# A change to a kernel

A Trainium2 kernel in Tile. Each change is traced through the code before it is run; then its result is given, and at the end why.

## The inputs

From the reference program:

~~~python
D_MODEL = 1024
BATCH = 1
SEQ = 512
DEPTH = 2
CTX_LEN = 256
GRID_W = 64
Q_BLOCK = 128
ROPE_BASE = 10000.0
HEAD_DIM = 64
N_BRANCH = 4
BRANCH_W = D_MODEL // N_BRANCH
MLA_HEADS = 4
MLA_Q_LORA = D_MODEL // 4
MLA_KV_LORA = D_MODEL // 8
MLA_NOPE = 64
MLA_ROPE = 32
MLA_V = 64
MLA_SCALE = (MLA_NOPE + MLA_ROPE) ** -0.5
RWKV_HEADS = 4
RWKV_N = 64
RWKV_DECAY_LORA = 64
RWKV_AAA_LORA = 64
RWKV_GN_EPS = 64e-5
RWKV_DECAY_SCALE = math.exp(-0.5)
RWKV_SPLITS = (BRANCH_W, BRANCH_W, BRANCH_W,
               RWKV_DECAY_LORA, RWKV_DECAY_LORA, RWKV_AAA_LORA, RWKV_AAA_LORA)
RWKV_SHIFT_W = sum(RWKV_SPLITS)
GQA_Q_HEADS = 4
GQA_KV_HEADS = 2
GQA_SCALE = HEAD_DIM ** -0.5
DIFF_HEADS = 4
DIFF_D = 32
DIFF_V = 64
DIFF_SCALE = DIFF_D ** -0.5
ALPHA = (2 * DEPTH) ** 0.25
BETA = (8 * DEPTH) ** -0.25
IN_W = sum(IN_SPLITS)
kernel_name = "hybrid_mla_rwkv7_gqa_diffattn_dit"
~~~

The reference program's inputs, by name, type and shape:

~~~text
x: float32 [1, 512, 1024]
c: float32 [1, 1024]
ctx: float32 [1, 256, 1024]
c_ctx: float32 [1024]
ada_w: float32 [2, 1024, 3072]
ada_b: float32 [2, 3072]
in_w: float32 [2, 1024, 7840]
mla_q_norm: float32 [2, 256]
mla_w_uq: float32 [2, 256, 384]
mla_kv_norm: float32 [2, 128]
mla_w_ukv: float32 [2, 128, 512]
rwkv_mu: float32 [2, 2, 1024]
rwkv_w0: float32 [2, 2, 256]
rwkv_w_up: float32 [2, 2, 64, 256]
rwkv_a0: float32 [2, 2, 256]
rwkv_a_up: float32 [2, 2, 64, 256]
rwkv_k_k: float32 [2, 256]
rwkv_k_a: float32 [2, 256]
rwkv_r_k: float32 [2, 256]
rwkv_gn_w: float32 [2, 256]
rwkv_gn_b: float32 [2, 256]
gqa_q_norm: float32 [2, 64]
gqa_k_norm: float32 [2, 64]
diff_lambda: float32 [2, 4, 32]
diff_subln: float32 [2, 64]
merge_b: float32 [2, 4096]
branch_w: float32 [2, 4, 256, 1024]
out_w: float32 [2, 1024, 1024]
ln_g: float32 [2, 1024]
ln_b: float32 [2, 1024]
~~~

## The kernel

This version passes the check below. Parts that the changes do not touch are left out, as marked.

~~~python
import math
from contextlib import ExitStack
import numpy as np
import concourse.bass as bass
import concourse.tile as tile
from concourse import mybir
from concourse._compat import with_exitstack
# ... lines 8 to 13 stand in the diff
DEPTH = 2
D = 1024
CTX = 256
LAT = 512
T = CTX + LAT
NT = T // 128
NCT = CTX // 128
GRID_W = 64
MLA_SCALE = 96 ** -0.5
GQA_SCALE = 64 ** -0.5
DIFF_SCALE = 32 ** -0.5
# ... lines 25 to 30 stand in the diff
    r = lambda a, n: np.arange(a, a + n)
    b = {}
    b["q0"], b["q1"], b["kv"] = r(0, 128), r(128, 128), r(256, 128)
    b["gkv"] = np.concatenate([r(2208, 256), r(384, 32)])
    b["gq"] = r(1952, 256)
    b["dk"], b["dq"], b["dv"] = r(2976, 256), r(2720, 256), r(3232, 256)
    for h in range(2):
        for n, o in (("r", 0), ("k", 256), ("v", 512)):
            b[f"{n}{h}"] = r(672 + o + 128 * h, 128)
    b["wd"], b["ad"] = r(672 + 768, 128), r(672 + 896, 128)
    for i, o in enumerate((416, 1696, 2464, 3488)):
        b[f"og{i}"] = r(o, 256)
    for i in range(4):
        for j in range(8):
            b[f"mg{i}_{j}"] = r(3744 + 1024 * i + 128 * j, 128)
    return b
def _offsets():
# ... lines 48 to 54 stand in the diff
for _n, _w in (("ada_b", 24), ("qn", 2), ("kvn", 1), ("mup", 8), ("mun", 8), ("w0", 4), ("a0", 4),
               ("kk", 2), ("ka", 2), ("rk", 2), ("mb", 32)):
    _PP[_n] = (_o, _w)
    _o += _w
NPP = _o
# ... lines 60 to 66 left out
def _consts():
    c = {}
    row = np.repeat(np.arange(LAT // GRID_W), GRID_W).astype(np.float32)
    col = np.tile(np.arange(GRID_W), LAT // GRID_W).astype(np.float32)
    for n in (64, 32):
# ... lines 72 to 74 left out
        cs, sn = np.cos(ang.astype(np.float64)), np.sin(ang.astype(np.float64))
# ... lines 76 to 94 left out
    c["sm0"] = np.tile(sm.reshape(1, 65 * GC), (128, 1))
# ... lines 96 to 99 left out
    sel = np.zeros((128, 128)); sel[0, :64] = 1; sel[1, 64:] = 1
    c["sel"] = sel
    c["ones"] = np.ones((128, 1))
# ... lines 103 to 112 stand in the diff
            lay[n] = (g, o - start, c[n].shape[1])
            o += c[n].shape[1]
        groups[g] = (start, o - start, names)
    return lay, groups
def _prep(inp):
    g = {k: np.asarray(v) for k, v in inp.items()}
    f = {}
    f["xin"] = np.concatenate([g["ctx"][0], g["x"][0]], 0)
    f["cc"] = np.stack([g["c_ctx"], g["c"][0]], -1).reshape(8, 128, 2).transpose(1, 0, 2).reshape(128, 16)
# ... lines 122 to 136 stand in the diff
    order = [0, 2, 4, 1, 3, 5, 6, 7]
    mk = lambda i: chunk(mu[:, i], 8)[:, :, order]
    vec = {
# ... lines 140 to 152 left out
def run(gen):
    while True:
        try:
            next(gen)
        except StopIteration as e:
            return e.value
def beside(first, second, rate):
    due = 0.0
    for _ in first:
# ... lines 162 to 166 left out
class _Kernel:
    def __init__(self, ctx, tc, a, out, tap):
# ... lines 169 to 172 left out
        self.cp = pool("cst")
        self.wp = pool("w", 2)
        self.xp = pool("xh", 16)
        self.op = pool("o", 3)
# ... lines 177 to 182 stand in the diff
        k = {} if bufs is None else {"bufs": bufs}
        return pool.tile(shape, dt, tag=tag, name=f"{tag}_{self.n}", **k)
# ... lines 185 to 187 left out
    def psum(self, **tags):
        st = ExitStack()
        self.ps = {}
        for k, (banks, bufs) in tags.items():
            self.ps[k] = (banks, st.enter_context(
                self.tc.tile_pool(name=f"ps{k}{self.n}", bufs=bufs, space=bass.MemoryType.PSUM)))
        return st
    def P(self, tag):
        banks, pool = self.ps[tag]
        return self.t(pool, [128, banks, 512] if banks > 1 else [128, 512], "ps" + tag)
    def rsqrt(self, y, a, shape):
# ... lines 199 to 202 left out
        u = self.t(self.sp, shape, "rsq", bufs=4)
        for _ in range(3):
# ... lines 205 to 216 stand in the diff
        eng.tensor_tensor(out=lo[:, :n], in0=raw[:, :n], in1=hi[:, :n].bitcast(F32), op=ALU.subtract)
        return hi, lo
    def mm3(self, outs, lh, ll, rh, rl, first, last):
        for p, (w, x) in enumerate(((lh, rh), (lh, rl), (ll, rh))):
            for o, s in outs:
                self.nc.tensor.matmul(o, lhsT=w, rhs=x[:, s] if s is not None else x,
                                      start=first and p == 0, stop=last and p == 2)
    def layer_norm_stats(self, x, eps):
# ... lines 225 to 232 left out
        rs = self.t(self.sp, [128, 1], "lnrs", bufs=4)
        self.rsqrt(rs, ve, [128, 1])
        return mv[:, 0:1], rs
    def load_consts(self):
# ... lines 237 to 239 left out
        self.ident = self.c["ident"]
        cc = self.t(self.cp, [128, 8, 2], "cc")
        nc.scalar.dma_start(out=cc.rearrange("p k c -> p (k c)"), in_=self.a["cc"])
        th = self.t(self.cp, [128, 8, 2], "cth")
        nc.scalar.activation(out=th, in_=cc, func=AF.Tanh, scale=0.5)
        nc.vector.tensor_scalar(out=th, in0=th, scalar1=0.5, scalar2=0.5, op0=ALU.mult, op1=ALU.add)
        nc.vector.tensor_tensor(out=cc, in0=cc, in1=th, op=ALU.mult)
# ... lines 247 to 258 stand in the diff
        nc = self.nc
        pp = self.t(self.cp, [128, NPP], "pp", bufs=2)
        nc.scalar.dma_start(out=pp, in_=self.a["pp"][l])
        hmb = self.t(self.cp, [128, 32], "hmb", bufs=2)
        o = _PP["mb"][0]
        nc.vector.tensor_scalar(out=hmb, in0=pp[:, o:o + 32], scalar1=0.5, scalar2=None, op0=ALU.mult)
        return {k: pp[:, o:o + w] for k, (o, w) in _PP.items()}, hmb
    def load_rows(self, l, names, pool):
        a, b = _BC[names[0]][0], sum(_BC[names[-1]])
# ... lines 268 to 309 stand in the diff
        self.nc.vector.tensor_scalar(out=xn, in0=x, scalar1=m, scalar2=r, op0=ALU.subtract, op1=ALU.mult)
    def make_xhat(self, xn, ad, mp):
# ... lines 312 to 326 stand in the diff
            eng = nc.gpsimd if d % 2 else nc.vector
# ... lines 328 to 360 stand in the diff
            hi, lo = self.w_split(self.a["inw"][l][:, off + k0 * n:off + (k0 + nk) * n], nk * n)
# ... lines 362 to 370 stand in the diff
                    s = slice(t * 128, t * 128 + 128)
                    for p, (x, w) in enumerate(((self.xh, hi), (self.xh, lo), (self.xl, hi))):
                        self.nc.tensor.matmul(ps[:, j * n:j * n + n], lhsT=x[k][:, s], rhs=w,
                                              start=k == 0 and p == 0 and j == 0,
# ... lines 375 to 381 stand in the diff
        if len(shape) == 4:
            return v.rearrange("p (a b c) -> p a b c", a=shape[1], b=shape[2])
        return v if len(shape) == 2 else v.rearrange("p (a b) -> p a b", a=shape[1])
    def rope(self, x, nh, n):
# ... lines 386 to 388 left out
        S = self.c[f"S{n}"].rearrange("p (t d) -> p t d", t=4)
        for a in range(0, 4, 2):
# ... lines 391 to 393 left out
            v.tensor_tensor(out=w[..., :h], in0=xt[..., h:], in1=bro(S[..., :h]), op=ALU.mult)
            v.tensor_tensor(out=w[..., h:], in0=xt[..., :h], in1=bro(S[..., h:]), op=ALU.mult)
            self.nc.gpsimd.tensor_tensor(out=xt, in0=xt, in1=bro(C), op=ALU.mult)
# ... lines 397 to 404 stand in the diff
    @staticmethod
    def parts(toks):
        return [p for p in ([t for t in toks if t < NCT], [t for t in toks if t >= NCT]) if p]
    def operand(self, src, n, toks, kind):
        nc = self.nc
        g = {"mla": 1, "gq": 2, "gk": 2, "dq": 3, "dk": 3}[kind]
        if g > 1:
# ... lines 412 to 416 left out
            src = lambda t: dup[:, t, :m]
        n *= g
        hi = self.t(self.qp, [128, T], "qk", F32R)
        lo = self.t(self.qp, [128, T], "qk", F32R) if kind in ("mla", "gq") else hi
        r = {"mla": slice(0, n), "gq": slice(0, n), "gk": slice(64, 128), "dq": slice(32, 64), "dk": slice(64, 96)}[kind]
        for tt in self.parts(toks):
# ... lines 423 to 427 left out
    def halves(ap, like):
        return ap.rearrange("p (h c) -> p h c", h=2) if len(like.shape) == 3 else ap
# ... lines 430 to 433 left out
        ps = self.P("S")
        sp = [(ps[:, 0, :CTX], slice(0, CTX))] if ctx else \
            [(ps[:, h, :384], slice(384 * h, 384 * h + 384)) for h in range(2)]
        for i, (qt, kt, n) in enumerate(passes):
# ... lines 438 to 447 left out
    def values(self, ps, rd, tt, v2, O, col):
        nc = self.nc
        nk = NCT if tt[0] < NCT else NT
        n = len(tt) * 128
        po = self.P("O")
        for k in range(nk):
            pt = self.P("T")
            for i, e in enumerate(ps):
                nc.tensor.transpose(pt[:, i * 128:i * 128 + 128], e[:, k * 128:k * 128 + 128], self.ident)
            hi = self.t(self.ep, [128, 512], "PH", F32R, bufs=2)
            lo = self.t(self.ep, [128, 512], "PL", F32R, bufs=2)
            nc.scalar.activation(out=hi[:, :n], in_=pt[:, :n], func=AF.Copy)
            nc.vector.tensor_tensor(out=lo[:, :n], in0=pt[:, :n], in1=hi[:, :n].bitcast(F32), op=ALU.subtract)
            nc.tensor.matmul(po[:, :n], lhsT=v2(k), rhs=hi[:, :n], start=k == 0, stop=False)
            nc.tensor.matmul(po[:, :n], lhsT=v2(k), rhs=lo[:, :n], start=False, stop=k == nk - 1)
        ot = self.t(self.ep, [128, 512], "OT", bufs=1)
        nc.scalar.activation(out=ot[:, :n], in_=po[:, :n], func=AF.Copy)
        pt = self.P("T")
        for i in range(len(tt)):
            nc.tensor.transpose(pt[:, i * 128:i * 128 + 128], ot[:, i * 128:i * 128 + 128], self.ident)
        a, b = tt[0], tt[-1] + 1
        o = O[:, a:b, col:col + 64]
        nc.vector.tensor_reduce(out=o, in_=pt[:, :n].rearrange("p (t h d) -> p t d h", t=len(tt), h=2), axis=AX.X, op=ALU.add)
        nc.vector.tensor_tensor(out=o, in0=o, in1=rd.unsqueeze(2).to_broadcast([128, len(tt), 64]), op=ALU.mult)
    def soft_head(self, passes, toks, v2, O, col):
        nc = self.nc
        for tt in self.parts(toks):
# ... lines 475 to 481 left out
    def split_values(self, V2, t, src, nh, scale=None):
        nc = self.nc
        hi, lo = V2[:, t, :, :64], V2[:, t, :, 64:]
# ... lines 485 to 487 left out
        else:
            nc.scalar.activation(out=hi, in_=src, func=AF.Copy, scale=scale)
            nc.vector.scalar_tensor_tensor(out=lo, in0=src, scalar=scale, in1=hi.bitcast(F32),
# ... lines 491 to 497 stand in the diff
                                 start=i == 0, stop=i == len(sqs) - 1)
        a, b = toks[0], toks[-1] + 1
        ms = self.t(self.sp, [128, NT], "ms")
# ... lines 501 to 506 left out
    def latent(self, l, name, gain, lat, sq):
        nc = self.nc
        hi = self.t(self.qp, [128, T], "qk", F32R)
        lo = self.t(self.qp, [128, T], "qk", F32R)
        def use(ps, s):
            nc.scalar.activation(out=sq[:, s], in_=ps, func=AF.Square)
# ... lines 513 to 525 stand in the diff
                for p, (x, ww) in enumerate(((h, wh), (h, wl), (lo, wh))):
                    nc.tensor.matmul(o, lhsT=x[:, s], rhs=ww[:, ws], start=c == 0 and p == 0,
                                     stop=c == len(hl) - 1 and p == 2)
            use(t, o)
    def mla_proj(self, l, qt, kr):
        nc = self.nc
        last = l == DEPTH - 1
        toks = range(NT)
# ... lines 534 to 536 left out
        sq = self.scr([128, 2, T])
# ... lines 538 to 541 left out
        sq = self.scr([128, 2, T])
        kl = self.latent(l, "kv", self.pp["kvn"], False, sq[:, 0])
        rk = self.sum_sq([sq[:, 0]], toks, 128, 1e-6, 1.0, "rkv")
        def use(t, o):
            o = o.rearrange("p (h c) -> p h c", h=4)
            nc.scalar.activation(out=Ks[:, t, :, :64], in_=o[..., :64], func=AF.Copy, scale=rk[:, t:t + 1])
            self.split_values(V2, t, o[..., 64:], 4, rk[:, t:t + 1])
# ... lines 549 to 562 left out
        sq = self.scr([128, k, nh * 64])
# ... lines 564 to 580 left out
        toks = range(NT)
# ... lines 582 to 584 left out
        def use(t, o):
            nc.vector.tensor_copy(kr[:, t], o[:, 256:])
            nc.scalar.activation(out=Ks[:, t], in_=o[:, :128], func=AF.Copy)
            self.split_values(V2, t, o[:, 128:256].rearrange("p (h d) -> p h d", h=2), 2)
# ... lines 589 to 609 left out
        toks = range(NT)
# ... lines 611 to 619 left out
    def diff_attn(self, l, qt, O, Qs, Ks, V2):
        nc = self.nc
        toks = range(NT)
        lam_init = 0.8 - 0.6 * math.exp(-0.3 * l)
        lm = self.bc["lam"].rearrange("p (a b d) -> p a b d", a=2, b=2)
# ... lines 625 to 654 left out
        self.scale_heads(O, 4, qt, r, "sub")
    @staticmethod
    def po(t):
# ... lines 658 to 669 stand in the diff
        nc.vector.scalar_tensor_tensor(out=mid, in0=raw[:, 0:770], scalar=self.pp["mup"][:, idx:idx + 1], in1=mid,
                                       op0=ALU.mult, op1=ALU.add)
        nc.vector.scalar_tensor_tensor(out=mid, in0=raw[:, 2:772], scalar=self.pp["mun"][:, idx:idx + 1], in1=mid,
                                       op0=ALU.mult, op1=ALU.add)
        return o
    def rwkv_vectors(self, l):
        v, pp = self.nc.vector, self.pp
# ... lines 677 to 696 left out
    def rwkv(self, l, O, new, need_ctx):
        nc, v, sc, gp = self.nc, self.nc.vector, self.nc.scalar, self.nc.gpsimd
# ... lines 699 to 704 stand in the diff
        sc.activation(out=wd, in_=wd, func=AF.Tanh)
        ad = yield from self.shifted(l, "ad", 7, "ad")
        seg = ((1, 257, 0), (259, 771, 1))
        for hp in range(2):
            for n, w in self.lora.items():
                for d in range(2):
                    nc.scalar.dma_start(out=w[64 * d:64 * d + 64, d],
                                        in_=self.a[n][l][64 * d:64 * d + 64, hp * 128:hp * 128 + 128])
            k = yield from self.shifted(l, f"k{hp}", 3 * hp + 1, "k")
            r = yield from self.shifted(l, f"r{hp}", 3 * hp, "r")
# ... lines 715 to 721 stand in the diff
                nc.tensor.matmul(ps[:, 2 * t:2 * t + 2], lhsT=sq[:, self.po(t):self.po(t) + 128], rhs=c["bones"],
                                 start=True, stop=True)
            ss = self.t(self.sp, [128, 12], "kss")
# ... lines 725 to 742 stand in the diff
            env = dict(l=l, hp=hp, need_ctx=need_ctx, k=k, r=r, vv=vv, kkn=kkn, wd=wd, ad=ad, YT=YT, ks=ks,
# ... lines 744 to 747 left out
            S = {}
# ... lines 749 to 758 left out
            while gens:
# ... lines 760 to 763 left out
                        gens.remove(x)
# ... lines 765 to 776 stand in the diff
                for t in (a, a + 1):
                    nc.tensor.transpose(ps[:, (t - a) * 128:(t - a) * 128 + 128], YT[:, t * 128:t * 128 + 128], self.ident)
# ... lines 779 to 788 left out
                sq = self.t(self.rp, [128, 260], "tmp2", bufs=2)[:, :256]
# ... lines 790 to 793 left out
                rs = self.t(self.sp, [128, n], "grs")
# ... lines 795 to 801 left out
    def rwkv_prepare(self, env, d, g, st):
        nc, v, sc, gp = self.nc, self.nc.vector, self.nc.scalar, self.nc.gpsimd
        c, hp = self.c, env["hp"]
        W = 64 * GC
        off = self.po(g * W // 128) + (g * W) % 128
# ... lines 807 to 815 left out
        ps = self.P("B")
# ... lines 817 to 820 left out
        sc.activation(out=lw[:, :, inc], in_=p3(ps), func=AF.Tanh, scale=0.5, bias=self.hw0[:, col:col + 1])
        tha = tmp(64)
        sc.activation(out=tha, in_=ps[:, W:2 * W].rearrange("p (c t) -> p c t", c=GC), func=AF.Tanh, scale=0.5,
                      bias=self.ha0[:, col:col + 1])
# ... lines 825 to 830 left out
        P = self.t(self.rp, [128, GC, 65], "P", bufs=2)
        sc.activation(out=P, in_=cum, func=AF.Exp, scale=-HALF_DECAY)
        iP = tmp(64)
        sc.activation(out=iP, in_=cum[:, :, inc], func=AF.Exp, scale=HALF_DECAY)
# ... lines 835 to 838 left out
            v.tensor_tensor(out=KR[H[h], :, h, 0], in0=ch(env["kkn"])[H[h]], in1=P[H[h], :, exc], op=ALU.mult)
# ... lines 840 to 842 left out
        v.scalar_tensor_tensor(out=u, in0=tha, scalar=1.0, in1=ch(env["kkn"]), op0=ALU.add, op1=ALU.mult)
# ... lines 844 to 851 left out
                gp.tensor_tensor(out=ch(env["ks"]), in0=ch(env["ks"]), in1=kd, op=ALU.add)
            else:
                gp.tensor_copy(ch(env["ks"]), kd)
# ... lines 855 to 871 left out
        v.tensor_tensor(out=Z, in0=Z, in1=b4("eye2"), op=ALU.add)
# ... lines 873 to 899 left out
                        nc.tensor.matmul(ps[H[1 - h], i * 64:i * 64 + 64], lhsT=env["vv"][H[h], off + 64 * i:off + 64 * i + 64],
                                         rhs=self.ident[H[h], H[h]], start=True, stop=True)
# ... lines 902 to 917 left out
    def rwkv_chunks(self, env, d, g, st, S):
        nc, v, sc = self.nc, self.nc.vector, self.nc.scalar
        H = [slice(0, 64), slice(64, 128)]
        KR, G, BT, SV, AV, Z, P, end = (st[k] for k in ("KR", "G", "BT", "SV", "AV", "Z", "P", "end"))
        W = 64 * GC
# ... lines 923 to 956 left out
                env["ysum"].add(g)
# ... lines 958 to 972 stand in the diff
            lo = self.t(self.mp, [128, T], "oT", F32R, bufs=4)
            for tt in self.parts(toks):
                ps, s = self.tok_T(lambda t: O[:, t, c * 128:(c + 1) * 128], 128, tt, "A")
                nc.scalar.activation(out=h[:, s], in_=ps, func=AF.Copy)
                nc.vector.tensor_tensor(out=lo[:, s], in0=ps, in1=h[:, s].bitcast(F32), op=ALU.subtract)
# ... lines 978 to 1012 stand in the diff
        for j in range(8):
            a = self.t(self.xp, [128, T], "xh", F32R)
            b = self.t(self.xp, [128, T], "xh", F32R)
            nc.scalar.activation(out=a[:, w], in_=y[j][:, w], func=AF.Copy, scale=0.25)
            nc.vector.scalar_tensor_tensor(out=b[:, w], in0=y[j][:, w], scalar=0.25, in1=a[:, w].bitcast(F32),
                                           op0=ALU.mult, op1=ALU.subtract)
            yh.append(a)
# ... lines 1020 to 1049 stand in the diff
            nc.gpsimd.dma_start(out=x, in_=K.a["xin"][t * 128:(t + 1) * 128])
# ... lines 1051 to 1057 stand in the diff
        qt = range(NCT, NT) if last else range(NT)
        K.pp, K.hmb = vec
# ... lines 1060 to 1066 stand in the diff
            m = K.mla_proj(l, qt, kr)
            O[0] = newO()
# ... lines 1069 to 1075 left out
        for i in (0, 2, 3):
            K.tap(f"o{i}_{l}", O[i])
        if only == "attn":
# ... lines 1079 to 1096 stand in the diff
                                return
                        yield
                beside(scan(), merges((0, 2, 3)), 1.0)
                K.tap(f"o1_{l}", O[1])
# ... lines 1101 to 1120 stand in the diff
                    if last:
                        nc.sync.dma_start(out=K.out[(t - NCT) * 128:(t - NCT + 1) * 128], in_=h[t])
# ... lines 1123 to 1130 stand in the diff
    K = _Kernel(ctx, tc, a, out, tap)
# ... lines 1132 to 1144 left out
~~~

## The check

Each version is built for the chip and then run in the instruction-level simulator with its race detector on. The run must end, and the outputs must be finite and agree with the reference within bounds. A version can fail by a data race, a semaphore race, a deadlock, NaN or inf, wrong values, a read of memory that it has not written, or a refusal by the build. The simulator fills memory that was never written with NaN and refuses most reads of bytes that still belong to an earlier tile. Tile gives a tile its slot at its first write; tiles of one tag take their slots in the order in which the code first writes them, while other ready work may be reordered; a deadlock over slots is found when the kernel is built.

## Change 1, to the kernel above

~~~diff
--- before.py
+++ after.py
@@ -8,6 +8,7 @@
 F32 = mybir.dt.float32
 F32R = mybir.dt.float32r
 I32 = mybir.dt.int32
+BF16 = mybir.dt.bfloat16
 AF = mybir.ActivationFunctionType
 ALU = mybir.AluOpType
 AX = mybir.AxisListType
@@ -25,6 +26,7 @@
 HALF_DECAY = 0.5 * math.exp(-0.5)
 ALPHA = (2 * DEPTH) ** 0.25
 GN_EPS = 64e-5
+WCOLS = 1280
 NKRZ = 2
 GC = 2
 def _cols():
@@ -48,7 +50,7 @@
     off, o = {}, 0
     for n, c in _cols().items():
         off[n] = (o, len(c))
-        o += 8 * len(c)
+        o += 8 * len(c) + (256 if n[:2] == "mg" else 0)
     return off, o
 _PP = {}
 _o = 0
@@ -103,10 +105,12 @@
     return {k: v.astype(np.float32) for k, v in c.items()}
 _ROPE = ("C64", "S64", "C32", "S32")
 _ALWAYS = ("ident", "ones")
+_MASKS = ("sm0", "sm1", "eye2", "gm0", "gm1") + tuple(f"lm{d}_{l}" for d in range(2) for l in range(6))
 def _const_layout():
     lay, o = {}, 0
     c = _consts()
-    groups = {"rope": _ROPE, "always": _ALWAYS, "rwkv": tuple(n for n in c if n not in _ROPE + _ALWAYS)}
+    groups = {"rope": _ROPE, "always": _ALWAYS, "masks": _MASKS,
+              "rwkv": tuple(n for n in c if n not in _ROPE + _ALWAYS + _MASKS)}
     for g, names in groups.items():
         start = o
         for n in names:
@@ -122,15 +126,18 @@
     order = [x for j in range(8) for x in (8 + j, j)] + list(range(16, 24))
     ada = g["ada_w"].reshape(DEPTH, 4, 2, 128, 24, 128)[:, :, :, :, order].reshape(DEPTH, 4, 2, 128, 6, 512)
     f["adaw"] = ada.transpose(0, 3, 4, 1, 2, 5).reshape(DEPTH, 128, 24 * 1024)
-    cols = _cols()
-    f["inw"] = np.concatenate(
-        [g["in_w"][:, :, c].reshape(DEPTH, 8, 128, len(c)).transpose(0, 2, 1, 3).reshape(DEPTH, 128, 8 * len(c))
-         for c in cols.values()], -1)
+    brw = g["branch_w"].reshape(DEPTH, 4, 2, 128, 8, 128).transpose(0, 3, 1, 4, 2, 5).reshape(DEPTH, 128, 32, 256)
+    blocks = []
+    for n, c in _cols().items():
+        blocks.append(g["in_w"][:, :, c].reshape(DEPTH, 8, 128, len(c)).transpose(0, 2, 1, 3).reshape(DEPTH, 128, 8 * len(c)))
+        if n[:2] == "mg":
+            i, j = n[2:].split("_")
+            blocks.append(brw[:, :, int(i) * 8 + int(j)])
+    f["inw"] = np.concatenate(blocks, -1)
     f["wuq"] = g["mla_w_uq"].reshape(DEPTH, 2, 128, 384).transpose(0, 2, 1, 3).reshape(DEPTH, 128, 768)
     f["wukv"] = g["mla_w_ukv"]
     f["wup"] = g["rwkv_w_up"].reshape(DEPTH, 128, 256)
     f["aup"] = g["rwkv_a_up"].reshape(DEPTH, 128, 256)
-    f["brw"] = g["branch_w"].reshape(DEPTH, 4, 2, 128, 8, 128).transpose(0, 3, 1, 4, 2, 5).reshape(DEPTH, 128, 8192)
     f["outw"] = g["out_w"].reshape(DEPTH, 8, 128, 2, 512).transpose(0, 2, 3, 1, 4).reshape(DEPTH, 128, 8192)
     chunk = lambda a, n: a.reshape(DEPTH, n, 128).transpose(0, 2, 1)
     mu = g["rwkv_mu"]
@@ -177,6 +184,7 @@
         self.sp = pool("sm", 2)
         self.xs = self.t(pool("dram", space=bass.MemoryType.DRAM), [T, D], "xs")
         self.flip = 0
+        self.wbusy = False
         self.flip2 = 0
     def t(self, pool, shape, tag, dt=F32, bufs=None):
         self.n += 1
@@ -205,12 +213,17 @@
             v.tensor_tensor(out=u, in0=y, in1=y, op=ALU.mult)
             v.scalar_tensor_tensor(out=u, in0=u, scalar=-0.5, in1=a, op0=ALU.mult, op1=ALU.mult)
             v.scalar_tensor_tensor(out=y, in0=u, scalar=1.5, in1=y, op0=ALU.add, op1=ALU.mult)
-    def w_split(self, src, n):
-        nc = self.nc
-        raw = self.t(self.wp, [128, 1152], "raw", bufs=2)
+    def w_split(self, src, n, where=None):
+        nc = self.nc
+        raw = self.t(self.wp, [128, WCOLS], "raw", bufs=2)
         nc.sync.dma_start(out=raw[:, :n], in_=src)
-        hi = self.t(self.wp, [128, 1152], "whi", F32R, bufs=2)
-        lo = self.t(self.wp, [128, 1152], "wlo", F32R, bufs=2)
+        if where is None:
+            hi = self.t(self.wp, [128, WCOLS], "whi", F32R, bufs=2)
+            lo = self.t(self.wp, [128, WCOLS], "wlo", F32R, bufs=2)
+        else:
+            pool, tag, bufs = where
+            hi = self.t(pool, [128, 1024], tag + "hi", F32R, bufs=bufs)
+            lo = self.t(pool, [128, 1024], tag + "lo", F32R, bufs=bufs)
         nc.scalar.activation(out=hi[:, :n], in_=raw[:, :n], func=AF.Copy)
         self.flip ^= 1
         eng = nc.vector if self.flip else nc.gpsimd
@@ -247,12 +260,23 @@
         cs = self.t(self.cp, [128, 8, 4], "cs", F32R)
         nc.vector.tensor_copy(cs[:, :, 0:2], cc)
         nc.vector.tensor_tensor(out=cs[:, :, 2:4], in0=cc, in1=cs[:, :, 0:2].bitcast(F32), op=ALU.subtract)
-        self.cs = cs
+        self.cs, self.cc = cs, cc
     def load_group(self, group, pool):
         lay, groups = _const_layout()
         o, n, names = groups[group]
         ct = self.t(pool, [128, n], "cst" + group, bufs=1)
         self.nc.scalar.dma_start(out=ct, in_=self.a["cst"][:, o:o + n])
+        for k in names:
+            self.c[k] = ct[:, lay[k][1]:lay[k][1] + lay[k][2]]
+    def load_masks(self, pool):
+        lay, groups = _const_layout()
+        o, n, names = groups["masks"]
+        ct = self.t(pool, [128, n], "cstmasks", BF16, bufs=1)
+        for i in range(0, n, 1024):
+            raw = self.t(self.wp, [128, WCOLS], "raw", bufs=2)
+            m = min(1024, n - i)
+            self.nc.scalar.dma_start(out=raw[:, :m], in_=self.a["cst"][:, o + i:o + i + m])
+            self.nc.scalar.activation(out=ct[:, i:i + m], in_=raw[:, :m], func=AF.Copy)
         for k in names:
             self.c[k] = ct[:, lay[k][1]:lay[k][1] + lay[k][2]]
     def layer_vectors(self, l):
@@ -268,42 +292,53 @@
         bc = self.t(pool, [128, b - a], "bc", bufs=1)
         self.nc.scalar.dma_start(out=bc, in_=self.a["bc"][l][a:b].partition_broadcast(128))
         self.bc = {k: bc[:, _BC[k][0] - a:sum(_BC[k]) - a] for k in names}
-    def ada(self, l, pp, pool, tag):
-        nc = self.nc
-        ad = self.t(self.cp, [128, 24, 2], "ada", bufs=2)
-        for b in range(6):
-            ps = self.P(tag)
-            o = ps[:4, 0] if len(ps.shape) == 3 else ps[:4]
+    def new_ada(self):
+        return self.t(self.cp, [128, 24, 2], "ada", bufs=2)
+    def ada(self, l, ad, pp, pool, blocks, split):
+        nc = self.nc
+        m = 4 if split else 2
+        for b in blocks:
+            ps = self.P("A")
             for q in range(4):
                 c = (b * 4 + q) * 1024
-                hi, lo = self.w_split(self.a["adaw"][l][:, c:c + 1024], 1024)
+                src = self.a["adaw"][l][:, c:c + 1024]
+                yield from self.take_w()
+                if split:
+                    ws = self.w_split(src, 1024)
+                else:
+                    ws = [self.t(self.wp, [128, WCOLS], "raw", bufs=2)]
+                    nc.sync.dma_start(out=ws[0][:, :1024], in_=src)
                 for k in range(2):
-                    for p, w in enumerate((hi, lo)):
-                        nc.tensor.matmul(o, lhsT=self.cs[:, 2 * q + k], rhs=w[:, k * 512:k * 512 + 512],
-                                         start=q == 0 and k == 0 and p == 0, stop=q == 3 and k == 1 and p == 1)
-            row = self.t(pool, [128, T], "mth", bufs=2)
-            nc.scalar.activation(out=row[:4, :512], in_=o, func=AF.Copy)
-            ps = self.P(tag)
-            o = ps[:, 0] if len(ps.shape) == 3 else ps
+                    x = (self.cs if split else self.cc)[:, 2 * q + k]
+                    for p, w in enumerate(ws):
+                        nc.tensor.matmul(ps[:m], lhsT=x, rhs=w[:, k * 512:k * 512 + 512],
+                                         start=q == 0 and k == 0 and p == 0, stop=q == 3 and k == 1 and p == len(ws) - 1)
+                self.wbusy = False
+                yield
+            row = self.t(pool, [128, 512], "mth", bufs=3)
+            nc.scalar.activation(out=row[:m, :512], in_=ps[:m], func=AF.Copy)
+            ps = self.P("A")
             for j in range(4):
-                nc.tensor.transpose(o[:, 4 * j:4 * j + 4], row[:4, j * 128:(j + 1) * 128], self.ident[:4, :4])
+                nc.tensor.transpose(ps[:, m * j:m * j + m], row[:m, j * 128:(j + 1) * 128], self.ident[:m, :m])
+            yield
             a4 = ad[:, 4 * b:4 * b + 4]
-            yield
-            nc.vector.tensor_reduce(out=a4, in_=o[:, :16].rearrange("p (j h s) -> p j s h", j=4, h=2), axis=AX.X, op=ALU.add)
+            if split:
+                nc.vector.tensor_reduce(out=a4, in_=ps[:, :16].rearrange("p (j h s) -> p j s h", j=4, h=2), axis=AX.X, op=ALU.add)
+            else:
+                nc.vector.tensor_copy(a4, ps[:, :8].rearrange("p (j s) -> p j s", j=4))
             for j in range(4):
                 jj = 4 * b + j
                 nc.vector.tensor_scalar(out=ad[:, jj], in0=ad[:, jj], scalar1=pp["ada_b"][:, jj:jj + 1],
                                         scalar2=1.0 if jj < 16 and jj % 2 == 0 else 0.0, op0=ALU.add, op1=ALU.add)
-        return ad
     def gate_rows(self, ad, seg):
         nc = self.nc
-        ps = self.P("A")
-        for k in range(8):
-            nc.tensor.matmul(ps[:, k // 4, (k % 4) * 128:(k % 4) * 128 + 128],
-                             lhsT=ad[:, 16 + k, seg:seg + 1].to_broadcast([128, 128]), rhs=self.ident,
-                             start=True, stop=True)
         g = self.t(self.hp, [128, 1024], f"gate{seg}", bufs=1)
-        nc.scalar.activation(out=g.rearrange("p (h c) -> p h c", h=2), in_=ps, func=AF.Copy)
+        for h in range(2):
+            ps = self.P("A")
+            for k in range(4):
+                nc.tensor.matmul(ps[:, k * 128:k * 128 + 128], lhsT=ad[:, 16 + 4 * h + k, seg:seg + 1].to_broadcast([128, 128]),
+                                 rhs=self.ident, start=True, stop=True)
+            nc.scalar.activation(out=g[:, 512 * h:512 * h + 512], in_=ps, func=AF.Copy)
         return g
     def normalise(self, x, xn, eps=1e-6):
         m, r = self.layer_norm_stats(x, eps)
@@ -312,15 +347,15 @@
         nc = self.nc
         self.xh, self.xl = [], []
         for d in range(8):
-            ps = self.P("A")
-            for t in range(NT):
-                o = ps[:, 0, t * 128:t * 128 + 128] if t < NCT else ps[:, 1, (t - NCT) * 128:(t - NCT) * 128 + 128]
-                nc.tensor.transpose(o, xn[t][:, d * 128:(d + 1) * 128], self.ident)
             m = self.t(mp, [128, T], "mt", bufs=2)
-            nc.vector.tensor_scalar(out=m[:, :CTX], in0=ps[:, 0, :CTX], scalar1=ad[:, 2 * d, 0:1],
-                                    scalar2=ad[:, 2 * d + 1, 0:1], op0=ALU.mult, op1=ALU.add)
-            nc.scalar.activation(out=m[:, CTX:], in_=ps[:, 1, :], func=AF.Identity, scale=ad[:, 2 * d, 1:2],
-                                 bias=ad[:, 2 * d + 1, 1:2])
+            for tt in self.parts(range(NT)):
+                ps, w = self.tok_T(lambda t: xn[t][:, d * 128:(d + 1) * 128], 128, tt, "A")
+                if tt[0] < NCT:
+                    nc.vector.tensor_scalar(out=m[:, w], in0=ps, scalar1=ad[:, 2 * d, 0:1],
+                                            scalar2=ad[:, 2 * d + 1, 0:1], op0=ALU.mult, op1=ALU.add)
+                else:
+                    nc.scalar.activation(out=m[:, w], in_=ps, func=AF.Identity, scale=ad[:, 2 * d, 1:2],
+                                         bias=ad[:, 2 * d + 1, 1:2])
             h = self.t(self.xp, [128, T], "xh", F32R)
             lo = self.t(self.xp, [128, T], "xh", F32R)
             nc.vector.tensor_copy(h, m)
@@ -328,33 +363,34 @@
             eng.tensor_tensor(out=lo, in0=m, in1=h.bitcast(F32), op=ALU.subtract)
             self.xh.append(h)
             self.xl.append(lo)
-    def segs(self, mode, ps, m=128):
-        if mode == "even":
-            return [(ps[:m, h, :384], slice(384 * h, 384 * h + 384)) for h in range(2)]
-        if mode == "seg":
-            return [(ps[:m, 0, :CTX], slice(0, CTX)), (ps[:m, 1, :LAT], slice(CTX, T))]
-        return [(ps[:m, 0, :LAT], slice(CTX, T))]
-    def t_block(self, l, name, mode):
+    def take_w(self):
+        while self.wbusy:
+            yield
+        self.wbusy = True
+    @staticmethod
+    def cuts(mode):
+        return {"even": [slice(0, 384), slice(384, T)], "seg": [slice(0, CTX), slice(CTX, T)], "lat": [slice(CTX, T)]}[mode]
+    def t_block(self, l, name, mode, use):
         off, n = _offsets()[0][name]
-        hi, lo = self.w_split(self.a["inw"][l][:, off:off + 8 * n], 8 * n)
-        ps = self.P("A")
-        outs = self.segs(mode, ps)
-        for k in range(8):
-            self.mm3(outs, hi[:, k * n:(k + 1) * n], lo[:, k * n:(k + 1) * n], self.xh[k], self.xl[k], k == 0, k == 7)
-            yield
-        return ps
-    def t_halves(self, l, name, lat, use):
-        off, n = _offsets()[0][name]
-        hi, lo = self.w_split(self.a["inw"][l][:, off:off + 8 * n], 8 * n)
-        for s in ([slice(CTX, T)] if lat else [slice(0, 384), slice(384, T)]):
-            ps = self.P("P")[:, :s.stop - s.start]
+        yield from self.take_w()
+        m = 8 * n + (256 if name[:2] == "mg" else 0)
+        hi, lo = self.w_split(self.a["inw"][l][:, off:off + m], m)
+        for s in self.cuts(mode):
+            ps = self.P("A")[:, :s.stop - s.start]
             for k in range(8):
                 self.mm3([(ps, s)], hi[:, k * n:(k + 1) * n], lo[:, k * n:(k + 1) * n], self.xh[k], self.xl[k],
                          k == 0, k == 7)
-            use(ps, s)
-    def m_block(self, l, name, toks, use, tag="P"):
+                if k % 2:
+                    yield
+            if m == 8 * n:
+                use(ps, s)
+            else:
+                use(ps, s, hi[:, 8 * n:m], lo[:, 8 * n:m])
+        self.wbusy = False
+    def m_block(self, l, name, toks, use):
         off, n = _offsets()[0][name]
-        kt = 1152 // n
+        yield from self.take_w()
+        kt = WCOLS // n
         pieces = []
         for k0 in range(0, 8, kt):
             nk = min(kt, 8 - k0)
@@ -362,9 +398,7 @@
             pieces += [(hi[:, i * n:i * n + n], lo[:, i * n:i * n + n]) for i in range(nk)]
         per = 2 if n <= 256 else 1
         for i in range(0, len(toks), per):
-            ps = self.P(tag)
-            if len(ps.shape) == 3:
-                ps = ps[:, 0]
+            ps = self.P("A")
             tt = toks[i:i + per]
             for k, (hi, lo) in enumerate(pieces):
                 for j, t in enumerate(tt):
@@ -375,7 +409,9 @@
                                               stop=k == 7 and p == 2 and j == len(tt) - 1)
             for j, t in enumerate(tt):
                 use(t, ps[:, j * n:j * n + n])
-            yield
+            if i + per < len(toks):
+                yield
+        self.wbusy = False
     def scr(self, shape):
         n = math.prod(shape[1:])
         v = self.t(self.ap, [128, 1536], "scr", bufs=1)[:, :n]
@@ -397,8 +433,6 @@
             v.tensor_tensor(out=xt, in0=xt, in1=w, op=ALU.add)
     def tok_T(self, src, n, toks, tag):
         ps = self.P(tag)
-        if len(ps.shape) == 3:
-            ps = ps[:, 0]
         for i, t in enumerate(toks):
             self.nc.tensor.transpose(ps[:n, i * 128:i * 128 + 128], src(t), self.ident)
         return ps[:n, :len(toks) * 128], slice(toks[0] * 128, (toks[-1] + 1) * 128)
@@ -491,7 +525,7 @@
                                            op0=ALU.mult, op1=ALU.subtract)
     def sum_sq(self, sqs, toks, mean, eps, scale, tag):
         nc = self.nc
-        ps = self.P("P")
+        ps = self.P("A")
         for t in toks:
             for i, s in enumerate(sqs):
                 nc.tensor.matmul(ps[:, t:t + 1], lhsT=s[:, t * 128:t * 128 + 128], rhs=self.c["ones"],
@@ -513,13 +547,13 @@
             nc.scalar.activation(out=hi[:, s], in_=ps, func=AF.Copy, scale=gain)
             nc.vector.scalar_tensor_tensor(out=lo[:, s], in0=ps, scalar=gain, in1=hi[:, s].bitcast(F32),
                                            op0=ALU.mult, op1=ALU.subtract)
-        self.t_halves(l, name, lat, use)
+        run(self.t_block(l, name, "lat" if lat else "even", use))
         return hi, lo
     def up_proj(self, w, n, hl, toks, use):
         nc = self.nc
         wh, wl = self.w_split(w, len(hl) * n)
         for t in toks:
-            o = self.P("P")[:, :n]
+            o = self.P("A")[:, :n]
             s = slice(t * 128, t * 128 + 128)
             for c, (h, lo) in enumerate(hl):
                 ws = slice(c * n, c * n + n)
@@ -658,12 +692,13 @@
         return 1 + 128 * t if t < NCT else 3 + 128 * t
     def shifted(self, l, name, idx, tag):
         nc = self.nc
-        ps = yield from self.t_block(l, name, "seg")
-        raw = self.t(self.wp, [128, 1024], "raw", bufs=2)[:, :772]
+        raw = self.t(self.rp, [128, 772], "rawsh", bufs=1)
         for a, b in ((0, 1), (257, 259), (771, 772)):
             nc.gpsimd.memset(raw[:, a:b], 0.0)
-        nc.scalar.activation(out=raw[:, 1:257], in_=ps[:, 0, :CTX], func=AF.Copy)
-        nc.scalar.activation(out=raw[:, 259:771], in_=ps[:, 1, :], func=AF.Copy)
+        def use(ps, s):
+            a = 1 if s.start == 0 else 259
+            nc.scalar.activation(out=raw[:, a:a + s.stop - s.start], in_=ps, func=AF.Copy)
+        yield from self.t_block(l, name, "seg", use)
         o = self.t(self.rp, [128, 772], tag, bufs=1)
         nc.vector.tensor_scalar(out=o, in0=raw, scalar1=self.mu0[:, idx:idx + 1], scalar2=None, op0=ALU.mult)
         mid = o[:, 1:771]
@@ -699,6 +734,7 @@
         toks = range(NT) if need_ctx else range(NCT, NT)
         pp, c = self.pp, self.c
         self.load_group("rwkv", self.rp)
+        self.load_masks(self.rp)
         self.load_rows(l, _BC_RWKV, self.rp)
         self.rwkv_vectors(l)
         wd = yield from self.shifted(l, "wd", 6, "wd")
@@ -715,7 +751,7 @@
             vv = yield from self.shifted(l, f"v{hp}", 3 * hp + 2, "v")
             kkn = self.t(self.rp, [128, 772], "kkn", bufs=1)
             v.tensor_scalar(out=kkn, in0=k, scalar1=pp["kk"][:, hp:hp + 1], scalar2=None, op0=ALU.mult)
-            sq = self.t(self.wp, [128, 1024], "raw", bufs=2)
+            sq = self.t(self.rp, [128, 772], "rawsh", bufs=1)
             sc.activation(out=sq[:, :772], in_=kkn, func=AF.Square)
             ps = self.P("B")
             for t in range(NT):
@@ -725,18 +761,16 @@
             v.tensor_scalar(out=ss, in0=ps[:, :12], scalar1=1e-12, scalar2=None, op0=ALU.add)
             rs = self.t(self.sp, [128, 12], "krs")
             self.rsqrt(rs, ss, [128, 12])
-            psr = self.P("A")
-            for t in range(NT):
-                o = psr[:2, 0, t * 128:t * 128 + 128] if t < NCT else psr[:2, 1, (t - NCT) * 128:(t - NCT) * 128 + 128]
-                nc.tensor.transpose(o, rs[:, 2 * t:2 * t + 2], self.ident)
-            rr = self.t(self.wp, [128, 1024], "raw", bufs=2)[:2]
-            sc.activation(out=rr[:, :CTX], in_=psr[:2, 0, :CTX], func=AF.Copy)
-            sc.activation(out=rr[:, CTX:T], in_=psr[:2, 1, :], func=AF.Copy)
-            psb = self.P("A")
+            rr = self.t(self.rp, [128, 772], "rawsh", bufs=1)[:2]
             for a, b, i in seg:
-                nc.tensor.matmul(psb[:, i, :b - a], lhsT=c["sel"][:2], rhs=rr[:, a - 1 - 2 * i:b - 1 - 2 * i],
-                                 start=True, stop=True)
-                v.scalar_tensor_tensor(out=kkn[:, a:b], in0=kkn[:, a:b], scalar=-1.0, in1=psb[:, i, :b - a],
+                ps = self.P("A")
+                for t in (range(NCT) if i == 0 else range(NCT, NT)):
+                    j = t - NCT * i
+                    nc.tensor.transpose(ps[:2, j * 128:j * 128 + 128], rs[:, 2 * t:2 * t + 2], self.ident)
+                sc.activation(out=rr[:, a:b], in_=ps[:2, :b - a], func=AF.Copy)
+                ps = self.P("A")
+                nc.tensor.matmul(ps[:, :b - a], lhsT=c["sel"][:2], rhs=rr[:, a:b], start=True, stop=True)
+                v.scalar_tensor_tensor(out=kkn[:, a:b], in0=kkn[:, a:b], scalar=-1.0, in1=ps[:, :b - a],
                                        op0=ALU.mult, op1=ALU.mult)
             YT = self.t(self.rp, [128, T], "YT", bufs=1)
             ks = self.t(self.rp, [128, 772], "ks", bufs=1)
@@ -765,12 +799,12 @@
                 yield
             if hp == 0:
                 Y = O[1] = new()
-            psb = self.P("A")
             for a, b, i in (seg if need_ctx else seg[1:]):
+                psb = self.P("A")
                 v.scalar_tensor_tensor(out=ks[:, a:b], in0=ks[:, a:b], scalar=pp["rk"][:, hp:hp + 1], in1=r[:, a:b],
                                        op0=ALU.mult, op1=ALU.mult)
-                nc.tensor.matmul(psb[:, i, :b - a], lhsT=c["bones3"], rhs=ks[:, a:b], start=True, stop=True)
-                v.tensor_tensor(out=ks[:, a:b], in0=vv[:, a:b], in1=psb[:, i, :b - a], op=ALU.mult)
+                nc.tensor.matmul(psb[:, :b - a], lhsT=c["bones3"], rhs=ks[:, a:b], start=True, stop=True)
+                v.tensor_tensor(out=ks[:, a:b], in0=vv[:, a:b], in1=psb[:, :b - a], op=ALU.mult)
             for a in range(toks[0], NT, 2):
                 b, n, cs = a + 2, 4, slice(hp * 128, hp * 128 + 128)
                 ps = self.P("B")
@@ -958,15 +992,14 @@
     def out_gate(self, l, i, O, toks):
         nc = self.nc
         def use(t, g):
-            th = self.t(self.mp, [128, T], "mth", bufs=2)[:, :256]
+            th = self.t(self.mp, [128, 512], "mth", bufs=3)[:, :256]
             nc.scalar.activation(out=th, in_=g, func=AF.Tanh, scale=0.5)
             nc.vector.scalar_tensor_tensor(out=th, in0=th, scalar=1.0, in1=g, op0=ALU.add, op1=ALU.mult)
             nc.gpsimd.tensor_tensor(out=O[:, t], in0=O[:, t], in1=th, op=ALU.mult)
-        yield from self.m_block(l, f"og{i}", toks, use, "A")
+        yield from self.m_block(l, f"og{i}", toks, use)
     def merge(self, l, i, O, toks, y, first):
         nc = self.nc
         mode = "even" if len(toks) == NT else "lat"
-        w = slice(0, T) if mode == "even" else slice(CTX, T)
         oh, ol = [], []
         for c in range(2):
             h = self.t(self.mp, [128, T], "oT", F32R, bufs=4)
@@ -978,35 +1011,20 @@
             oh.append(h)
             ol.append(lo)
         for j in range(8):
-            o = (i * 8 + j) * 256
-            bh, bl = self.b_split(self.a["brw"][l][:, o:o + 256])
-            pg = yield from self.t_block(l, f"mg{i}_{j}", mode)
-            pb = self.P("A")
-            outs = self.segs(mode, pb)
-            for c in range(2):
-                s = slice(c * 128, c * 128 + 128)
-                self.mm3(outs, bh[:, s], bl[:, s], oh[c], ol[c], c == 0, c == 1)
-                yield
-            v = lambda p: p[:, :, :384] if mode == "even" else p[:, 0, :]
-            th = self.t(self.mp, [128, T], "mth", bufs=2)
-            tv = self.halves(th[:, w], v(pg))
-            nc.scalar.activation(out=tv, in_=v(pg), func=AF.Tanh, scale=0.5, bias=self.hmb[:, i * 8 + j:i * 8 + j + 1])
-            if first:
-                yv = self.halves(y[j][:, w], v(pg))
-                nc.vector.scalar_tensor_tensor(out=yv, in0=tv, scalar=1.0, in1=v(pb), op0=ALU.add, op1=ALU.mult)
-            else:
-                nc.vector.scalar_tensor_tensor(out=tv, in0=tv, scalar=1.0, in1=v(pb), op0=ALU.add, op1=ALU.mult)
-                nc.gpsimd.tensor_tensor(out=y[j][:, w], in0=y[j][:, w], in1=th[:, w], op=ALU.add)
-    def b_split(self, src):
-        nc = self.nc
-        raw = self.t(self.mp, [128, 256], "braw", bufs=1)
-        nc.sync.dma_start(out=raw, in_=src)
-        hi = self.t(self.mp, [128, 256], "bhi", F32R, bufs=2)
-        lo = self.t(self.mp, [128, 256], "blo", F32R, bufs=2)
-        nc.scalar.activation(out=hi, in_=raw, func=AF.Copy)
-        nc.vector.tensor_tensor(out=lo, in0=raw, in1=hi.bitcast(F32), op=ALU.subtract)
-        return hi, lo
-    def out_proj(self, l, y, toks, ad, h):
+            def use(pg, s, bh, bl):
+                pb = self.P("A")[:, :s.stop - s.start]
+                for c in range(2):
+                    w = slice(c * 128, c * 128 + 128)
+                    self.mm3([(pb, s)], bh[:, w], bl[:, w], oh[c], ol[c], c == 0, c == 1)
+                th = self.t(self.mp, [128, 512], "mth", bufs=3)[:, :s.stop - s.start]
+                nc.scalar.activation(out=th, in_=pg, func=AF.Tanh, scale=0.5, bias=self.hmb[:, i * 8 + j:i * 8 + j + 1])
+                if first:
+                    nc.vector.scalar_tensor_tensor(out=y[j][:, s], in0=th, scalar=1.0, in1=pb, op0=ALU.add, op1=ALU.mult)
+                else:
+                    nc.vector.scalar_tensor_tensor(out=th, in0=th, scalar=1.0, in1=pb, op0=ALU.add, op1=ALU.mult)
+                    nc.gpsimd.tensor_tensor(out=y[j][:, s], in0=y[j][:, s], in1=th, op=ALU.add)
+            yield from self.t_block(l, f"mg{i}_{j}", mode, use)
+    def out_proj(self, l, y, toks, ad, h, use):
         nc = self.nc
         w = slice(toks[0] * 128, T)
         yh, yl = [], []
@@ -1020,30 +1038,30 @@
             yl.append(b)
         g = {s: self.gate_rows(ad, s) for s in ((0, 1) if toks[0] == 0 else (1,))}
         for hf in range(2):
-            tiles = [self.P("A") for _ in range(-(-len(toks) // 2))]
-            out = {t: tiles[i // 2][:, i % 2] for i, t in enumerate(toks)}
+            ws = []
             for k0 in range(0, 8, 2):
                 o = (hf * 8 + k0) * 512
-                wh, wl = self.w_split(self.a["outw"][l][:, o:o + 1024], 1024)
-                for k in (k0, k0 + 1):
-                    ws = slice((k - k0) * 512, (k - k0) * 512 + 512)
-                    for t in toks:
-                        s = slice(t * 128, t * 128 + 128)
-                        for p, (x, ww) in enumerate(((yh, wh), (yh, wl), (yl, wh))):
-                            nc.tensor.matmul(out[t], lhsT=x[k][:, s], rhs=ww[:, ws], start=k == 0 and p == 0,
-                                             stop=k == 7 and p == 2)
+                wh, wl = self.w_split(self.a["outw"][l][:, o:o + 1024], 1024, (self.hp, "ow", 4))
+                ws += [(wh[:, i:i + 512], wl[:, i:i + 512]) for i in (0, 512)]
             for t in toks:
+                s = slice(t * 128, t * 128 + 128)
                 c = slice(hf * 512, hf * 512 + 512)
+                ps = self.P("A")
+                for k in range(8):
+                    self.mm3([(ps, None)], yh[k][:, s], yl[k][:, s], *ws[k], k == 0, k == 7)
                 u = self.t(self.hp, [128, 512], "ou", bufs=2)
-                nc.vector.tensor_tensor(out=u, in0=out[t], in1=g[0 if t < NCT else 1][:, c], op=ALU.mult)
+                nc.vector.tensor_tensor(out=u, in0=ps, in1=g[0 if t < NCT else 1][:, c], op=ALU.mult)
                 nc.vector.scalar_tensor_tensor(out=h[t][:, c], in0=h[t][:, c], scalar=ALPHA, in1=u,
                                                op0=ALU.mult, op1=ALU.add)
+                if hf == 1:
+                    use(t)
 def _run_layers(K, only=None):
     nc, tc = K.nc, K.tc
     K.load_consts()
     mk = lambda name, bufs=1: tc.tile_pool(name=name, bufs=bufs)
     vec = K.layer_vectors(0)
-    with mk("xn0") as xp0, K.psum(A=(2, 3), B=(1, 2)):
+    ad = K.new_ada()
+    with mk("xn0") as xp0, K.psum(A=(1, 8)):
         xn = []
         for t in range(NT):
             x = K.t(xp0, [128, 1024], "xn", bufs=NT)
@@ -1051,7 +1069,7 @@
             xn.append(x)
         for t in range(NT):
             K.normalise(xn[t], xn[t])
-        ad = run(K.ada(0, vec[0], xp0, "B"))
+        run(K.ada(0, ad, vec[0], xp0, range(4), False))
         K.make_xhat(xn, ad, xp0)
     for l in range(DEPTH):
         last = l == DEPTH - 1
@@ -1060,7 +1078,7 @@
         O = {}
         newO = lambda: K.t(K.op, [128, NT, 256], "O")
         with mk(f"qk{l}", 7) as K.qp, mk(f"ep{l}", 5) as K.ep, mk(f"at{l}") as K.ap, \
-                K.psum(S=(2, 2), T=(1, 2), O=(1, 1), P=(1, 1)):
+                K.psum(S=(2, 2), T=(1, 2), O=(1, 1), A=(1, 1)):
             K.load_group("rope", K.ap)
             K.load_rows(l, _BC_ATTN, K.ap)
             Kg, Vg, kr = K.gkv_proj(l)
@@ -1079,18 +1097,20 @@
             return
         with mk(f"y{l}") as yp:
             y = [K.t(yp, [128, T], f"y{j}") for j in range(8)]
-            with mk(f"rw{l}") as K.rp, mk(f"mg{l}") as K.mp, K.psum(A=(2, 2), B=(1, 3), Y=(1, 1)):
+            with mk(f"rw{l}") as K.rp, mk(f"mg{l}") as K.mp, K.psum(A=(1, 4), B=(1, 3), Y=(1, 1)):
                 nxt = {}
                 def merges(which):
                     for i in which:
                         yield from K.out_gate(l, i, O[i], qt)
                         yield from K.merge(l, i, O[i], qt, y, i == 0)
+                        if i == 0 and l == 0:
+                            yield from K.ada(0, ad, vec[0], K.mp, range(4, 6), True)
                         if i == 2 and not last:
                             nxt["vec"] = K.layer_vectors(l + 1)
-                            nxt["ad"] = yield from K.ada(l + 1, nxt["vec"][0], K.mp, "A")
+                            nxt["ad"] = K.new_ada()
+                            yield from K.ada(l + 1, nxt["ad"], nxt["vec"][0], K.mp, range(6), True)
                 def scan():
-                    with tc.high_priority():
-                        gen = K.rwkv(l, O, newO, not last)
+                    gen = K.rwkv(l, O, newO, not last)
                     while True:
                         with tc.high_priority():
                             if next(gen, 0) == 0:
@@ -1101,20 +1121,17 @@
                 if only == "mix":
                     return
                 run(merges((1,)))
-                if not last:
-                    vec, adn = nxt["vec"], nxt["ad"]
-            with mk(f"h{l}") as K.hp, K.psum(A=(2, 3), B=(1, 2)):
+            with mk(f"h{l}") as K.hp, K.psum(A=(1, 8)):
                 h = {}
                 for t in qt:
                     h[t] = K.t(K.hp, [128, 1024], "h", bufs=NT)
                     nc.gpsimd.dma_start(out=h[t], in_=K.a["xin"][t * 128:(t + 1) * 128] if l == 0 else
                                         K.xs[t * 128:(t + 1) * 128])
-                K.out_proj(l, y, qt, ad, h)
                 g = K.t(K.hp, [128, 1024], "lng", bufs=1)
                 nc.scalar.dma_start(out=g, in_=K.a["lng"][l].partition_broadcast(128))
                 b = K.t(K.hp, [128, 1024], "lnb", bufs=1)
                 nc.scalar.dma_start(out=b, in_=K.a["lnb"][l].partition_broadcast(128))
-                for t in qt:
+                def use(t):
                     K.normalise(h[t], h[t], 1e-5)
                     nc.vector.tensor_tensor(out=h[t], in0=h[t], in1=g, op=ALU.mult)
                     nc.gpsimd.tensor_tensor(out=h[t], in0=h[t], in1=b, op=ALU.add)
@@ -1123,8 +1140,9 @@
                     else:
                         nc.sync.dma_start(out=K.xs[t * 128:(t + 1) * 128], in_=h[t])
                         K.normalise(h[t], h[t])
+                K.out_proj(l, y, qt, ad, h, use)
                 if not last:
-                    ad = adn
+                    vec, ad = nxt["vec"], nxt["ad"]
                     K.make_xhat([h[t] for t in range(NT)], ad, K.hp)
 @with_exitstack
 def tile_kernel(ctx, tc, a, out, tap=None, only=None):
~~~

### Trace

**Step 1. The hunks in order.**
- New `BF16`, `WCOLS = 1280`. `_offsets` gives each `mg` block 256 more columns. The `masks` group is split from `rwkv`.
- `_prep`: branch weights are interleaved into `inw`, and `brw` goes.
- `wbusy` flag. `w_split` tiles become 1280 wide, with optional pool `where`.
- `load_masks` stages through `raw` into a BF16 tile.
- `ada` takes blocks and `split`, and uses one-bank `A` tiles. `gate_rows` and `make_xhat` use one bank.
- `take_w`, `cuts`, and a `t_block` with a callback. `m_block` drops its tag; `tok_T` loses its 3-D case.
- `sum_sq`, `latent`, `up_proj` use `A`.
- `shifted` and rwkv scratch move to `rawsh`, bufs=1. `psr`/`psb` go one bank at a time.
- `merge` works per segment. `out_proj` holds eight weight tiles and calls `use(t)`.
- `_run_layers`: PSUM pools reshaped, gate blocks of layer 0 computed in `merges`.

**Step 2. Do offsets and data agree?** `mg` has n=128, so 8·128+256 = 1280 columns, both in `_offsets` and in `blocks`. The `brw` transpose yields (depth, p, i, j, c, col), reshaped to 32×256, and index `int(i)*8+int(j)` equals the removed offset `(i * 8 + j) * 256`. `m` = 1280 = `WCOLS`, so `hi[:, 8*n:m]` is columns 1024 to 1279, all written by `w_split`. In `m_block`, n=256 gives kt=5: pieces of 1280 and 768 columns. For n=288, kt=4 and 1152 columns. At most two pieces, matching `whi` bufs=2.

**Step 3. PSUM banks.** Start: 8. Attention: S 4 + T 2 + O 1 + A 1 = 8. Rwkv: 4+3+1 = 8. Output: 8. The widest segment is 512 fp32 columns, one bank. Each `t_block` segment has its own tile, starting at `k == 0 and p == 0`, so no second open group shares a bank. The PSUM page's rule that a start clears a whole bank's bits, on the quadrants it writes, is respected. In `gate_rows` four groups share a bank, but each is one matmul with start and stop; later clears leave the data.

**Step 4. Can `wbusy` spin for ever?** `run(self.t_block(...))` would spin if the flag were already set. In attention every generator run to the end clears it: `t_block` and `m_block` end with `self.wbusy = False`, and `ada` clears it per q. With `beside`, scan takes the flag first for `wd`; merges polls and yields. Scan keeps retaking it without a yield between `wd`, `ad`, k, r, v; each advances, so it ends at the chunk work. Merges then retakes it from j to j, and scan's hp=1 may poll throughout. Merges still advances and clears the flag at its end. This is starvation, not a cycle. The body of `beside` is left out, but it must advance the second generator as before.

**Step 5. Slots under the interleaving.** Could the four `A` slots fill with mutual waiters? Merge holds `pg` and `pb`: two. `ada` holds one across `yield`, but in the same generator as merge, so not together. Scan holds one at a time. The total is three of four. Held `whi`/`wlo` pairs belong to one holder, because the flag covers them. While `ada` waits without the flag it holds no weight tile.

**Step 6. `O` has three slots and O[1] is a fourth.** O[1] needs O[0] gated and read. Merges now starts late, after scan's v. For O[0] it needs `out_gate` (three groups, two yields) and then `tok_T`, emitted before the first `t_block` yield. The chunk loop `while gens` has its own `yield` printed and those of the generators it steps left out, but it covers six groups in two directions, more than merges needs. No wait in the printed lines runs from O[0]'s readers to O[1].

**Step 7. `rawsh` with one slot.** First trip: memsets at 0, 257–258, 771; `use` writes 1:257 and 259:771. All 772 columns are written before `tensor_scalar` reads them. The next `rawsh` comes after those readers. `sq` is read by the `bones` matmuls, which lead to `ss`, `rs` and then `rr`, so the slot is free when `rr` is written. `rr[:, 1:257]` and `rr[:, 259:771]` are each written just before their `sel` matmul with the same slice. Transposes: i=1 gives t=2..5, j=0..3, filling 512 columns.

**Step 8. `ada`.** Unsplit: `cc` is [128,8,2] fp32, raw fp32, m=2; both operands are fp32. Row [2,512] is transposed to columns 2j, and `ps[:, :8]` is fully written. Blocks 0–3 give jj 0..15, and `make_xhat` reads at most `2*7+1` = 15. Blocks 4 and 5 come in `merges` after i=0 at l=0, before `gate_rows` reads jj 16..23. The closure still holds layer 0's `ad` and `vec`, since the rebinding now follows `out_proj`. Split: 16 columns as (j h s), matching hi/lo in `cs`.

**Step 9. BF16 masks.** Who writes them? `load_masks` covers 0..n in steps of 1024 through written `raw[:, :m]`. Printed use: `v.tensor_tensor(out=Z, in0=Z, in1=b4("eye2"))`, an elementwise op; VectorE converts inputs to fp32. `eye2` and the masks look like 0/1 data, exact in BF16. Most mask definitions and uses are left out, so a matmul on one cannot be excluded.

**Step 10. Merge and output.** `use` runs before j changes. `oh[c][:, s]` was filled by `parts(toks)`. `scalar_tensor_tensor` has one PSUM input, `pb`. Even cuts write all of y; lat writes 256:768, what `out_proj` reads at l=1. In `out_proj`, `use(t)` follows both halves of h[t]; `g` and `b` are loaded earlier.

**Step 11. Space in the output phase, per partition.** xh 16·3072 = 49152; w 6·5120 = 30720; O 18432; y 24576. The h pool: h 24576, gates 8192, ow 32768, ou 4096, lng and lnb 8192, mt 6144, that is 83968. The sum is 206848. The printed constants: always 544, cc, cth and cs 256, ada 384, pp 768, hmb 256, about 2208. That makes 209056 of about 212,800 (about 208 KiB), leaving about 3,800 for `sm` and unprinted constants. The `sm` tiles seen are [128,1] to [128,12] with two to four slots, tens of bytes each. It fits on the printed lines, narrowly. The rwkv phase total cannot be formed.

**Step 12. Weighing.** No order, slot or index fault was found. First among the remaining risks is space (output and rwkv phases), then BF16 masks in unseen operands. The riskiest new access is the reused single `rawsh` slot with weights held across yields; `self.wbusy = False` at each holder's end and the dependence of `rr` on `sq` through `rs` close it. The forecast is a pass.

Verdict before the run: it passes the check (chance of passing: 75 in 100).

### Result

The version passed the check.

## Why change 1 passed

A near version deadlocked:

~~~text
DeadlockException: Deadlock detected!
Tile rawsh_2245_9790 (needed by I-9791, InstMemset from kernel.py::685) is waiting for a slot of tag 'rawsh' of pool 'rw0' (bufs=1); all of that tag's slots are held by rawsh_2217_9527.
Tile whi_2219_9533 (needed by I-9535, InstActivation from kernel.py::226) is waiting for a slot of tag 'whi' of pool 'w' (bufs=2); all of that tag's slots are held by whi_2208_9455, whi_2211_9461.
Tile raw_2246_9794 (needed by I-9795, InstDMACopy from kernel.py::218) is waiting for a slot of tag 'raw' of pool 'w' (bufs=2); all of that tag's slots are held by raw_2218_9531, raw_2236_9698.
[cut]
~~~

From that version to this one:

~~~diff
--- before.py
+++ after.py
@@ -185,4 +185,5 @@
         self.xs = self.t(pool("dram", space=bass.MemoryType.DRAM), [T, D], "xs")
         self.flip = 0
+        self.wbusy = False
         self.flip2 = 0
     def t(self, pool, shape, tag, dt=F32, bufs=None):
@@ -302,4 +303,5 @@
                 c = (b * 4 + q) * 1024
                 src = self.a["adaw"][l][:, c:c + 1024]
+                yield from self.take_w()
                 if split:
                     ws = self.w_split(src, 1024)
@@ -312,4 +314,5 @@
                         nc.tensor.matmul(ps[:m], lhsT=x, rhs=w[:, k * 512:k * 512 + 512],
                                          start=q == 0 and k == 0 and p == 0, stop=q == 3 and k == 1 and p == len(ws) - 1)
+                self.wbusy = False
                 yield
             row = self.t(pool, [128, 512], "mth", bufs=3)
@@ -361,4 +364,8 @@
             self.xh.append(h)
             self.xl.append(lo)
+    def take_w(self):
+        while self.wbusy:
+            yield
+        self.wbusy = True
     @staticmethod
     def cuts(mode):
@@ -366,4 +373,5 @@
     def t_block(self, l, name, mode, use):
         off, n = _offsets()[0][name]
+        yield from self.take_w()
         m = 8 * n + (256 if name[:2] == "mg" else 0)
         hi, lo = self.w_split(self.a["inw"][l][:, off:off + m], m)
@@ -379,6 +387,8 @@
             else:
                 use(ps, s, hi[:, 8 * n:m], lo[:, 8 * n:m])
+        self.wbusy = False
     def m_block(self, l, name, toks, use):
         off, n = _offsets()[0][name]
+        yield from self.take_w()
         kt = WCOLS // n
         pieces = []
@@ -400,5 +410,7 @@
             for j, t in enumerate(tt):
                 use(t, ps[:, j * n:j * n + n])
-            yield
+            if i + per < len(toks):
+                yield
+        self.wbusy = False
     def scr(self, shape):
         n = math.prod(shape[1:])
~~~

The weak place is the two-slot `whi`/`wlo` pair shared by the interleaved generators. In `m_block`, n=256 gives `kt = WCOLS // n` = 5, hence two `w_split` calls: one block fills both slots and reads them in every group, across `yield`.

The near version lacks `take_w`. Its message has whi_2219 waiting while whi_2208 and whi_2211 hold the tag. The numbering fits one `m_block` (raw, hi, lo: three apart), then `shifted`: rawsh_2217, raw_2218, whi_2219. Likely closing edge, as the message is cut: the gate's remaining groups write `A` tiles that come after the scan block's in code order, and that block cannot run without whi. raw_2218 stays held for its activation; rawsh_2245 and raw_2246 queue behind.

Here `yield from self.take_w()` precedes the weight loads in `t_block`, `m_block` and each `ada` quarter, and `self.wbusy = False` follows the last matmul reading them, so no other generator's weight request falls between.

The deciding rule, slots taken at first write in code order per tag, is the builder's; the message shows its failure. The earlier kernel also took two pieces (1152 // 256 = 4) with no flag; what protected it there is not settled by the printed lines.

On a chip. No chip run of this version is shown, and a pass in the simulator leaves that open.

The trace in hindsight. Step 5 decided it: "Held `whi`/`wlo` pairs belong to one holder, because the flag covers them"; step 2 supplied the count of two pieces against two slots, and step 4 that the flag is always released. The trace did not spell out the cycle that the flag prevents.



The space sum recounts to 206848 and 209056, leaving about 3,800. The pass settles the open doubts on space, the BF16 masks and O[1]'s slot. Step 9 rested on left-out mask uses, step 11 on unprinted tiles, and steps 4 and 6 on the left-out bodies of `beside` and the chunk loop.

To carry over. When generators that share a weight pool are interleaved, count the slots one holder keeps across a `yield`, and, where they fill the tag, check that every other taker is kept out until the last reader has been written into the code, or that no such reader has to wait for that taker.
